# A change to a kernel

A Trainium2 kernel in raw Bass. Each change is traced through the code before it is run; then its result is given, and at the end why.

## The inputs

From the reference program:

~~~python
D_MODEL = 1024
BATCH = 1
SEQ = 512
DEPTH = 2
EXPAND = 2
D_INNER = EXPAND * D_MODEL
N_MEM = 256
EPS = 1e-6
NEG = -1e30
BIG = 1e30
POOL_WINDOWS = (2, 4, 8, 16)
POOL_WIDTH = 3 * D_INNER // 8
POOL_GROUP = POOL_WIDTH // len(POOL_WINDOWS)
RET_HEADS = 4
RET_DK = 128
RET_DV = 192
RET_CHUNK = 128
ROPE_BASE = 10000.0
MEM_HEADS = 4
MEM_DH = 128
MEM_WIDTH = MEM_HEADS * MEM_DH
NSA_HEADS = 12
NSA_KV = 2
NSA_HPG = NSA_HEADS // NSA_KV
NSA_DH = 128
CMP_BLOCK = 32
CMP_STRIDE = 16
CMP_HIDDEN = 256
SLC_BLOCK = 64
SLC_TOPK = 8
WINDOW = 512
NSA_QBLOCK = 32
REL_BUCKETS = 32
REL_MAX_DIST = 128
EVEN_SPLITS = (POOL_WIDTH, RET_HEADS * RET_DK, RET_HEADS * RET_DK, RET_HEADS * RET_DV, MEM_WIDTH, D_INNER)
ODD_SPLITS = (NSA_HEADS * NSA_DH,) + (NSA_KV * NSA_DH,) * 6 + (3 * NSA_HEADS, MEM_WIDTH, D_INNER)
EVEN_COLS = sum(EVEN_SPLITS)
ODD_COLS = sum(ODD_SPLITS)
DEPTH_2 = 1
FOURIER_WIDTH = D_MODEL // 2
FOURIER_GROUPS = 4
SSM_WIDTH = D_MODEL // 2
SSM_GROUP_CH = 16
def setup_inputs(seed=0):
    out = dict(first_inputs(seed))
    for name, value in second_inputs(seed + 1).items():
        if name != "x":
            out[name + "_2"] = value
    return out
def setup_inputs(seed=0):
    import zlib
    import numpy as np
    out = dict(_drawn_inputs(seed))
    spreads = {}
    factors = {'mem_norm_g': 5.456,
     'od_cmp_pe': 2.803,
     'od_cmp_b1': 46.024,
     'mix_norm_g_2': 2.912,
     'ssm_A_re_2': 64.0,
     'router_group_b_2': 15.666,
     'router_expert_b_2': 20.141,
     'final_norm_g_2': 8.107,
     'ssm_B_re_2': 2.764,
     'ssm_B_im_2': 2.688,
     'ssm_C_re_2': 2.878,
     'ssm_C_im_2': 2.97,
     'ffn_norm_g_2': 4.013}
    for name, (base, spread) in spreads.items():
        noise = np.random.default_rng([zlib.crc32(name.encode()), seed]).standard_normal(out[name].shape)
        drawn = base * np.exp(spread * noise) if base else spread * noise
        out[name] = __import__('jax').numpy.asarray(drawn.astype(out[name].dtype))
    for name, factor in factors.items():
        out[name] = (out[name] * factor).astype(out[name].dtype)
    return out
~~~

## The kernel

This version passes the check below. Parts that the changes do not touch are left out, as marked.

~~~python
from contextlib import ExitStack, contextmanager
import numpy as np
import concourse.bass as bass
from concourse import mybir
ALU = mybir.AluOpType
ACT = mybir.ActivationFunctionType
AX_X = mybir.AxisListType.X
F32 = mybir.dt.float32
F32R = mybir.dt.float32r
I32 = mybir.dt.int32
U32 = mybir.dt.uint32
P = 128
S = 512
NT = S // P
D = 1024
KD = D // P
EPS = 1e-6
BIG = 1e30
POOL_W, N_WIN = 768, 4
WINDOWS = (2, 4, 8, 16)
PG = POOL_W // N_WIN
PH = PG // 2
RH, RDK, RDV = 4, 128, 192
MH, MDH, N_MEM = 4, 128, 256
MT = N_MEM // P
D_IN = 2048
KI = D_IN // P
NH, NKV, DH = 12, 2, 128
HPG = NH // NKV
NCMP = 31
CMP_HID = 256
NBUCKET = 32
FW, FG = 512, 4
SG, SC, SN = 32, 16, 64
GP = SG // 2
L = 8
NCH = S // L
EG, EPG, NE = 8, 8, 64
DE = 512
KE = DE // P
SLOTS = 64
FOUR = 4
RUN = 4
XB = 15
NO_ROW = 2 * S
SLOT = 4096
RING, NRING = 0, 3
PIECE = 256
H0 = RING + NRING * SLOT
Y0 = H0 + 4096
U0 = Y0 + 8192
Z0 = U0 + 8192
C0 = Z0 + 17408
# ... lines 54 to 59 stand in the diff
    half = RDK // 2
    inv = np.float32(10000.0) ** (-np.arange(half, dtype=np.float32) / half)
    ang = (np.arange(S, dtype=np.float32)[:, None] * inv[None, :].astype(np.float32)).astype(np.float32)
    cos, sin = np.cos(ang.astype(np.float64)), np.sin(ang.astype(np.float64))
    sc = RDK ** -0.5
    rot = np.stack([cos * sc, sin * sc, cos, sin])
    c["rot"] = rot.reshape(4, NT, P, half).transpose(2, 0, 1, 3).reshape(P, -1).astype(np.float32)
    lg = np.log(1.0 - np.exp2(-5.0 - np.arange(RH)))
    diff = np.arange(S)[None, :] - np.arange(P)[:, None]
    dec = np.where(diff >= 0, np.exp(lg[:, None, None] * np.maximum(diff, 0)), 0.0)
    c["decay"] = dec.transpose(1, 0, 2).reshape(P, -1).astype(np.float32)
    s, t = np.arange(P)[:, None], np.arange(P)[None, :]
    band = []
    for w in WINDOWS:
        cur = ((t >= s) & (t - s < w)).astype(np.float64)
        first = cur / np.minimum(t + 1, w) - (s == t)
        prev = ((t + P - s) < w).astype(np.float64) / w
        band += [first, cur / w - (s == t), prev]
    c["band"] = np.stack(band).transpose(1, 0, 2).reshape(P, -1).astype(np.float32)
    def bucket(rel):
        n = np.maximum(rel, 0)
        nf = np.maximum(n, 1).astype(np.float32)
        large = 16 + (np.log(nf / np.float32(16)) / np.float32(np.log(8.0)) * np.float32(16)).astype(np.int32)
        return np.where(n < 16, n, np.minimum(large, 31))
    rel_n = np.arange(1024) - 512
    b, m = np.arange(16)[:, None], np.arange(64)[None, :]
    rel_c = (497 + b - 16 * m).reshape(-1)
    rel = np.concatenate([rel_n, rel_c])
    hot = np.zeros((NBUCKET + 1, 2048), np.float32)
    ok = rel >= 0
    hot[bucket(rel)[ok], np.nonzero(ok)[0]] = 1
    hot[NBUCKET, ~ok] = 1
    c["hot"] = hot
    c["from31"] = (np.arange(P) >= 31).astype(np.float32)[:, None]
    a = 2 * np.pi * np.outer(np.arange(S), np.arange(S)) / S
    half = np.concatenate([np.cos(a)[:, 0:S // 2 + 1], -np.sin(a)[:, 1:S // 2]], 1) / 256
    c["waves"] = half.reshape(NT, P, S).transpose(1, 0, 2).reshape(P, -1).astype(np.float32)
    a = 2 * np.pi * np.outer(np.arange(P), np.arange(P)) / P
    c["dft"] = np.concatenate([np.cos(a), np.sin(a)], 1).astype(np.float32)
    c["before"] = (s < t).astype(np.float32)
    c["row_code"] = (np.arange(P)[:, None] + P * np.arange(NT)[None, :] - NO_ROW).astype(np.float32)
    c["group_of"] = np.tile(np.arange(NE) // EPG, (P, 1)).astype(np.float32)
    c["iota"] = np.tile(np.arange(64, dtype=np.float32), (P, 1))
    return c
def view(k, off, *shape):
    n = int(np.prod(shape))
    ap = [t[:, off - lo:off - lo + n] for lo, hi, t in k.mem if lo <= off and off + n <= hi][0]
    if len(shape) == 2:
        return ap.rearrange("p (a b) -> p a b", a=shape[0])
    if len(shape) == 3:
        return ap.rearrange("p (a b c) -> p a b c", a=shape[0], b=shape[1])
    if len(shape) == 4:
        return ap.rearrange("p (a b c d) -> p a b c d", a=shape[0], b=shape[1], c=shape[2])
    return ap
# ... lines 114 to 132 left out
class Kernel:
    def __init__(self, nc, ctx, dram, out):
# ... lines 135 to 140 left out
        self.w_parts = nc.alloc_sbuf_tensor_at("w_parts", [P, 4 * KD * PIECE], F32R, offset=base + 4 * (RING + SLOT)
# ... lines 142 to 156 left out
        self.w_raw = nc.alloc_sbuf_tensor_at("w_raw", [P, 2 * KD * PIECE], F32, offset=base + 4 * RING).ap()
# ... lines 158 to 162 left out
        self.chunk_used = self.lasting_sem("chunk_used")
# ... lines 164 to 170 left out
        self.misc = C0 + 256
    def lasting_sem(self, name):
        return self.ctx.enter_context(self.nc.semaphore(name))
    def sem(self, name):
        s = self.nc.alloc_semaphore(name)
        self.phase_sems.append(s)
        return s
    @contextmanager
    def block(self):
        if self.now_open is None:
            self.now_open = ExitStack()
            self.current = self.now_open.enter_context(self.nc.Block(no_gpsimd_drain=True))
        yield self.current
    def close_block(self):
        self.now_open.close()
        self.now_open = None
    def end_phase(self):
        def clear(pool):
            self.nc.clear_and_free_semaphores(self.old_sems)
        if self.old_sems:
            self.current.gpsimd(clear)
        self.close_block()
        self.old_sems, self.phase_sems = self.phase_sems, []
    def clear_old(self):
        cleared = self.lasting_sem("old_semaphores_cleared")
        old, self.old_sems = self.old_sems, []
        with self.block() as block:
            @block.gpsimd
            def _(pool):
                self.nc.clear_and_free_semaphores(old)
                pool.sem_inc(cleared, 1)
            @block.sync
            def _(sp):
                sp.wait_ge(cleared, 1)
            @block.tensor
            def _(pe):
                pe.wait_ge(cleared, 1)
            @block.scalar
            def _(act):
                act.wait_ge(cleared, 1)
            @block.vector
            def _(dve):
                dve.wait_ge(cleared, 1)
    def link(self, eng, ins, which=None):
        c = which or self.dve_step
# ... lines 216 to 221 stand in the diff
    w = []
    def cols(phase, src, lo, n):
        w.append((phase, src.rearrange("(k p) n -> p k n", p=P)[:, :, lo:lo + n]))
    for layer in (d["ev_w_mem_kv"][0], d["od_w_mem_kv"][0]):
        for c in range(2):
            cols("mem_in", layer, 512 * c, 512)
    w.append(("mix_mid", d["w_fourier_out_2"][0].rearrange("(k p) n -> p k n", p=P)))
    w.append(("mix_mid", d["ssm_w_glu_2"][0].rearrange("(k p) n -> p k n", p=P)))
    w.append(("mix_mid", d["w_ssm_out_2"][0].rearrange("(k p) n -> p k n", p=P)))
    for c in range(2):
        cols("mix_out", d["w_out_2"][0], 512 * c, 512)
    return w
PHASES = ["mem_in", "even_in", "even_mix", "even_out", "odd_in", "nsa", "odd_out", "mix_in", "ssm", "mix_mid",
          "mix_out"]
SPLIT_PHASES = ("even_in", "even_out", "odd_in", "odd_out", "mix_in")
HALF = KD // 2
def column_blocks(*ranges):
    return [(what, lo + c, min(step, n - c), turned) for what, lo, n, step, turned in ranges
            for c in range(0, n, step)]
EVEN_IN = column_blocks(("za", 0, 768, 384, False), ("rq", 768, 512, 512, False), ("rk", 1280, 512, 512, False),
                 ("rv", 1792, 768, 384, False), ("xq", 2560, 512, 512, True), ("gate", 3072, 2048, 512, False))
ODD_IN = column_blocks(("gate", 3620, 512, 512, False), ("kcvc", 1536, 512, 512, True), ("q", 0, 1536, 512, True),
                ("xq", 3108, 512, 512, True), ("vwgl", 2816, 292, 292, False), ("gate", 5156, 512, 512, False),
                ("gate", 4132, 1024, 512, False))
ODD_LATE = (("ks", 2048, True), ("kw", 2560, True), ("vs", 2304, False))
LATE_W = NKV * DH
MIX_IN = column_blocks(("us", 512, 512, 512, False), ("uf", 0, 512, 512, True), ("gate", 1024, 2048, 512, False))
def load_weights(k, eng, phase, upto=None):
    at = PHASES.index(phase)
    while k.next_chunk < (len(k.chunks) if upto is None else upto):
        n = k.next_chunk
        use = PHASES.index(k.chunks[n][0])
        if (n >= NRING and PHASES.index(k.chunks[n - NRING][0]) > at
                or any(at <= PHASES.index(x) < use for x in SPLIT_PHASES)):
            return
        src = k.chunks[n][1]
        if n >= NRING:
            eng.wait_ge(k.chunk_used, {3: 2, 5: 4}.get(n, n - NRING + 1))
        a, b = src.shape[1], src.shape[2]
        eng.dma_start(view(k, k.slot(n), a, b), src).then_inc(k.w_loaded[n % NRING], 16)
        k.next_chunk += 1
def first_chunk(k, phase):
    return [i for i, c in enumerate(k.chunks) if c[0] == phase][0]
def wait_chunk(k, eng, n):
# ... lines 266 to 269 left out
        self.last, self.done, self.evac, self.place = last, done, evac, place
        self.bank = i % 8
def plan(table, first, row_tiles, on_act):
    groups, done, place = [], 0, {"act": 0, "dve": 0}
    base_col = {}
    for c, (what, lo, n, turned) in enumerate(table):
        base_col.setdefault(what, lo)
        tiles = n // P if turned else row_tiles
        for t in range(tiles):
# ... lines 279 to 282 left out
            groups.append(Group(len(groups), first + c, what, lo - base_col[what], n, turned, t, last, done, eng,
                                place[eng]))
    return groups
class Projection:
    def __init__(self, k, name, table, first, row_tiles, on_act, uT, n_tok):
        self.k, self.uT, self.n_tok = k, uT, n_tok
        self.groups = plan(table, first, row_tiles, on_act)
        self.group_done = k.sem(name + "_group_done")
        self.emptied = {"act": k.sem(name + "_emptied_by_act"), "dve": k.sem(name + "_emptied_by_dve")}
    def tensor(self, pe, between=None):
        k = self.k
        for g in self.groups:
# ... lines 295 to 301 left out
            w = view(k, k.slot(g.n), KD, g.width)
# ... lines 303 to 320 left out
class SplitProjection:
    def __init__(self, k, name, table, src, on_act=(), after=None, flip=0, by_tile=False):
        self.k, self.after, self.flip = k, after, flip
# ... lines 324 to 354 left out
    def sync(self, sp, begun=0):
# ... lines 356 to 361 left out
    def scalar_split(self, act, n):
        if n < len(self.table):
# ... lines 364 to 368 left out
            act.copy(self.part(n, 0), self.raw(n)).then_inc(self.high, 1)
# ... lines 370 to 374 left out
    def tensor(self, pe, guest=None, left=None, arrive=None, columns=None):
        k = self.k
        in_bank = {}
        for g in self.groups:
# ... lines 379 to 396 left out
            for kk in range(HALF):
# ... lines 398 to 400 left out
                for x, y in ((0, 0), (0, 1), (1, 0)):
                    first, last = ku == 0 and x + y == 0, ku == KD - 1 and x == 1
                    if g.turned:
                        mm = pe.matmul(out, w[x][:, kk, g.t * P:(g.t + 1) * P], u[:, y, ku, :], start=first, stop=last)
                    else:
                        mm = pe.matmul(out, u[:, x, ku, g.t * P:(g.t + 1) * P], w[y][:, kk, :], start=first, stop=last)
# ... lines 407 to 422 left out
        self.prior = prior
# ... lines 424 to 446 left out
        for kk in range(KD):
# ... lines 448 to 462 left out
        for kk in ks:
# ... lines 464 to 467 left out
        for kk in ks:
# ... lines 469 to 473 left out
        for kk in range(KD):
# ... lines 475 to 477 left out
class TileNorm:
# ... lines 479 to 494 left out
        order = [(0, 0), (0, 1), (1, 0), (1, 1), (2, 0), (3, 0), (2, 1), (3, 1)] if self.double else [
            (m, 0) for m in range(NT)]
# ... lines 497 to 507 left out
    def scalar_high(self, act, t):
        for j in range(2):
            act.wait_ge(self.turned, 2 * t + j + 1)
            act.copy(self.k.u_parts[:, 0, 4 * j:4 * j + 4, t * P:(t + 1) * P], self.bank(t, j)).then_inc(self.high, 1)
# ... lines 512 to 640 left out
def mem_in(k):
# ... lines 642 to 662 left out
    with k.block() as block:
        @block.sync
        def _(sp):
# ... lines 666 to 678 left out
            load_weights(k, sp, "mem_in", 2)
# ... lines 680 to 688 left out
            with nc.allow_non_contiguous_dma(reason="the first norm's gains, one per partition"):
                sp.dma_start(k.g_even, d["norm_g"][0].rearrange("(k p) -> p k", p=P)).then_inc(const_loaded, 16)
            load_weights(k, sp, "mem_in", 3)
# ... lines 692 to 694 left out
            load_weights(k, sp, "mem_in")
# ... lines 696 to 864 left out
def even_in(k):
# ... lines 866 to 885 left out
    no_rows, cleared, rows_zeroed = view(k, N0, D), k.sem("no_rows_set"), k.sem("rows_zeroed")
    with k.block() as block:
# ... lines 888 to 926 left out
        def _(act):
# ... lines 928 to 930 left out
            for g in pr.groups:
                if g.t == 0 and g.n:
                    pr.scalar_split(act, g.n + 1)
                if g.t == 0 and g.part and 1 <= g.block <= 4:
                    s, bank = g.block - 1, 4 * ((g.block + 1) % 2)
                    for i in range(4):
# ... lines 937 to 939 left out
                        act.copy(W1[i // 2][:, i % 2, :], k.ps[:, bank + i, :]).then_inc(w_out, 1)
# ... lines 941 to 1065 left out
def even_mix(k):
# ... lines 1067 to 1077 left out
    bn = view(k, k.misc + 1408, 2, NT, 6)
    mv = view(k, k.misc + 1456, 2, NT, 2)
    sd = view(k, k.misc + 1472, 2, NT, 3)
    ptmp = view(k, U0 + 6144, 2, PG)
    y = view(k, Y0, NT, D_IN)
    ma = MemAttention(k, "mem_e", 0, k.xqT, k.misc, k.misc + 1536)
# ... lines 1084 to 1094 left out
    with k.block() as block:
        @block.sync
        def _(sp):
# ... lines 1098 to 1101 left out
            load_weights(k, sp, "even_mix")
# ... lines 1103 to 1167 left out
        def _(act):
            for h in range(RH):
                act.wait_ge(turned, 2 * h + 1)
                act.copy(rqT[:, h, :], k.ps[:, 2 * h, :]).then_inc(copied_a, 1)
            def take_band(i):
# ... lines 1173 to 1175 left out
                act.copy(pooled[(i // 2) % 2][0:PH, i % 2, :], k.ps[0:PH, 3, :]).then_inc(pooled_by, 1)
# ... lines 1177 to 1264 left out
def out_projection(k, name, h_dram, spill, gains, loaded_ahead, split_ahead, table=False):
# ... lines 1266 to 1282 left out
    with k.block() as block:
# ... lines 1284 to 1323 left out
        def _(act):
            for n in range(KI // HALF):
                if n >= split_ahead:
                    pr.scalar_split(act, n)
                for kk in range(HALF * n, HALF * (n + 1)):
                    act.wait_ge(turned, kk + 1)
                    act.copy(parts[kk // KD][:, 0, kk % KD, :], k.ps[:, turned_bank(kk), :]).then_inc(high, 1)
# ... lines 1331 to 1357 left out
class LateColumns:
# ... lines 1359 to 1383 left out
    def scalar_split(self, act, j):
# ... lines 1385 to 1389 left out
        act.copy(self.part(j, 0), self.raw(j)).then_inc(self.high, 1)
# ... lines 1391 to 1416 left out
    def scalar_empty(self, act, i):
# ... lines 1418 to 1420 left out
        act.copy({"ks": k.ksT, "kw": k.kwT, "vs": k.vs}[what][:, t, :], self.bank(i)).then_inc(self.emptied, 1)
def odd_in(k):
# ... lines 1423 to 1436 left out
    raw, w2 = view(k, k.misc, CMP_HID), view(k, k.misc + 256, 2, 2, DH)
    b1, hid = view(k, k.misc + 768, 2, 2), view(k, k.misc + 772, 2, 2, NKV * NCMP)
# ... lines 1439 to 1450 left out
    with k.block() as block:
# ... lines 1452 to 1523 left out
        def _(act):
            for g in pr.groups:
# ... lines 1526 to 1542 left out
                if g.what == "vwgl":
                    act.copy(k.vw[:, g.t, :], bank[:, 0:256])
# ... lines 1545 to 1598 left out
def nsa(k):
# ... lines 1600 to 1603 left out
    y_cmp = [view(k, o, NH * DH) for o in (RING + 2048, RING + 8192, RING + 9728, H0 + 2560)]
    blocks = view(k, H0 + 1024, N_QUADS, QUAD * DH)
    pc = view(k, N0, NT, NH, 32)
    wide = view(k, N0 + 1536, NH, 56)
    pcT = view(k, N0 + 2208, NT, N_QUADS * P)
# ... lines 1609 to 1614 left out
    st = view(k, N0 + 3888, 4, 4, 2)
    c_low, c_sum, c_inv = (view(k, N0 + 3744 + 48 * i, NT, NH) for i in range(3))
    y = view(k, Y0, NT, D_IN)
    ma = MemAttention(k, "mem_o", 1, k.xqT, k.misc, k.misc + 1536, (2,), (4,))
# ... lines 1619 to 1638 left out
    with k.block() as block:
# ... lines 1640 to 1753 left out
        def _(act):
            def guest(u):
# ... lines 1756 to 1763 left out
                for use, at in c_at.items():
# ... lines 1765 to 1767 left out
                    if use[0] == "turn":
                        act.wait_ge(c_used, c_number(use))
                        act.copy(pcT[:, t, :], k.ps[:, c_bank(use), 0:N_QUADS * P]).then_inc(c_copied, 1)
                    elif use[0] == "mix":
                        if t == 0:
                            act.wait_ge(late.low, 2)
                        for q in range(N_QUADS):
                            act.wait_ge(c_used, c_number(("mix", t, q)))
                            act.copy(y_cmp[t][:, QUAD * DH * q:QUAD * DH * (q + 1)],
# ... lines 1777 to 1785 left out
            def take_turned(v):
# ... lines 1787 to 1790 left out
                act.copy(pT[v % 2][:, 0:w], k.ps[:, 4, 0:w]).then_inc(cop_a, 1)
# ... lines 1792 to 1873 left out
def mix_in(k):
# ... lines 1875 to 1881 left out
    KK = view(k, k.misc, 8, 15, SC)
    dD, dT = view(k, k.misc + 1920, SG, SC), view(k, k.misc + 2432, SG)
# ... lines 1884 to 1887 left out
    with k.block() as block:
# ... lines 1889 to 1892 left out
        def _(pool):
# ... lines 1894 to 1906 left out
            for b in range(4):
                pool.wait_ge(kk_ok, b + 1)
                pool.dma_start(k.kk_dram[:, 1920 * b:1920 * (b + 1)], view(k, k.misc, 1920)[0:SC]).then_inc(kk_st, 16)
# ... lines 1910 to 1923 left out
                            mm = pe.matmul(k.ps[0:SC, bank + 2 * dr + a, P * (g8 // 2):P * (g8 // 2 + 1)],
                                           Bb[half, ri, GP * dr + q, :],
                                           V[half, 2 * dr + ri, q, SC * dr:SC * dr + P], start=ri == 0, stop=ri == 1)
                mm.then_inc(k_mm, 1)
            def left(block):
                if 1 <= block <= 4:
                    pe.wait_ge(kk_ok, block)
            pr.tensor(pe, guest, left, lambda t, part: tail.tensor(pe, t, part))
        @block.scalar
        def _(act):
            for g in pr.groups:
                if g.t == 0 and g.n:
                    pr.scalar_split(act, g.n + 1)
                if g.ends and g.evac == "act":
                    pr.wait_group(act, g)
                    act.activation(y[:, g.t, g.col:g.col + g.width], k.ps[:, g.bank, 0:g.width],
                                   ACT.Sigmoid).then_inc(pr.emptied["act"], 1)
        @block.vector
        def _(dve):
            for g in pr.groups:
                if g.t == 0 and g.n:
                    pr.vector_split(dve, g.n + 1)
                if g.n == 1 and g.t == 0:
                    dve.wait_ge(small, 32)
                    k.link(dve, dve.tensor_tensor(dD[0:SC], spread(dT[0:SC, :], 2, SC),
                                                  spread(k.ident[0:SC, 0:SC], 1, SG), ALU.mult))
                if g.t == 0 and g.part and 1 <= g.block <= 4:
                    b, bank = g.block - 1, 4 * ((g.block + 1) % 2)
                    dve.wait_ge(k_mm, b + 1)
                    if b:
                        dve.wait_ge(kk_st, 16 * b)
                    f, back = (k.ps[0:SC, bank + 2 * dr:bank + 2 * dr + 2, :].rearrange("p a (q s) -> p a q s", q=4)
                               for dr in range(2))
                    by_a = KK[0:SC].rearrange("p (q a) s c -> p a q (s c)", a=2)
                    k.link(dve, dve.tensor_copy(by_a[:, :, :, SC * (L - 1):], f))
                    k.link(dve, dve.tensor_copy(by_a[:, :, :, 0:SC * (L - 1)], back[:, :, :, 0:SC * (L - 1)]))
                    lag0 = by_a[:, :, :, SC * (L - 1):SC * L]
                    k.link(dve, dve.tensor_tensor(lag0, lag0, back[:, :, :, SC * (L - 1):], ALU.add))
                    dve.tensor_tensor(KK[0:SC, :, L - 1, :], KK[0:SC, :, L - 1, :], dD[0:SC, 8 * b:8 * b + 8, :],
                                      ALU.add).then_inc(kk_ok, 1)
                if g.ends and g.evac == "dve":
                    pr.wait_group(dve, g)
                    dst = k.ufT[:, g.col // P + g.t, :] if g.turned else us[:, g.t, g.col:g.col + g.width]
                    dve.tensor_copy(dst, k.ps[:, g.bank, 0:S if g.turned else g.width]).then_inc(pr.emptied["dve"], 1)
# ... lines 1968 to 1974 stand in the diff
    SH = view(k, spare, 2, GP, NCH)
    W1 = [view(k, U0 + 4096 * dr, GP, 2, P) for dr in range(2)]
# ... lines 1977 to 1983 stand in the diff
    tmpS = view(k, Z0 + 4096, GP, NCH)
    R = view(k, Z0 + 7168, GP, NCH)
    Uc = view(k, k.misc, SG, NCH)
    dk = view(k, k.misc + 2048, 2 * GP)
    Hs = view(k, H0, 2 * 2, GP, NCH)
    (dk_in, u_by_g, u_T, u_out, s_ok, s_free, h_ok, t_in, t_used, y_mm, y_a, y_v, y_st) = (
        k.sem("ssm_" + n) for n in
        ("decay_loaded", "u_by_group", "u_turned", "u_copied", "s_done", "s_read", "states", "t_loaded", "t_used",
         "y_done", "y_copied_act", "y_copied_dve", "y_stored"))
    w_in = [k.sem(f"ssm_w_loaded{dr}") for dr in range(2)]
    dft_in, waves_in, fa_mm, fa_a, ft_mm, cs_a, ft_ok = (
        k.sem("four_" + n) for n in ("dft_loaded", "waves_loaded", "channels_done", "channels_copied", "tokens_done",
                                     "halves_copied", "joined"))
    k.four_halves_copied, k.four_joined = cs_a, ft_ok
    def y_bank(b, a):
        v = ysb[0:NCH].rearrange("p i (q a c) -> p i q a c", a=2, c=SC)
        return v[:, :, 4 * b:4 * b + 4, a, :]
    def y_sum(b, a):
        return k.ps[NCH * a:NCH * (a + 1), 4 + b, :].rearrange("p (g i c) -> p i g c", g=4, i=L)
    with k.block() as block:
        @block.gpsimd
        def _(pool):
            for b in range(4):
                pool.tensor_copy(u2g[0:NCH, 8 * b:8 * b + 8, :, :],
                                 u2[0:NCH, :, 8 * b:8 * b + 8, :].rearrange("p j g c -> p g j c")).then_inc(u_by_g, 1)
        @block.sync
        def _(sp):
            sp.dma_start(view(k, U0, 4096), k.w1_dram[:, 0:4096]).then_inc(w_in[0], 16)
            sp.dma_start(dk, k.keep_dram[:, 2176:2208]).then_inc(dk_in, 16)
            sp.dma_start(view(k, U0 + 4096, 4096), k.w1_dram[:, 4096:8192]).then_inc(w_in[1], 16)
            sp.dma_start(dft, d["dft"]).then_inc(dft_in, 16)
            sp.dma_start(waves, d["waves"].rearrange("p (m t) -> p m t", m=NT)).then_inc(waves_in, 16)
# ... lines 2016 to 2021 stand in the diff
            load_weights(k, sp, "ssm")
            sp.wait_ge(y_a, 4)
            sp.wait_ge(y_v, 4)
            sp.dma_start(k.ys_dram.rearrange("(c j) n -> c j n", j=L), ysb[0:NCH]).then_inc(y_st, 16)
            sp.wait_ge(y_st, 16)
        @block.tensor
        def _(pe):
            for g in range(SG):
                if g % 8 == 0:
                    pe.wait_ge(u_by_g, g // 8 + 1)
                t = pe.transpose(k.ps[:, g // 8, NCH * (g % 8):NCH * (g % 8 + 1)],
                                 u2g[0:NCH, g, :, :].rearrange("p j c -> p (j c)"), k.ident[0:NCH, 0:NCH])
                if g % 8 == 7:
                    t.then_inc(u_T, 1)
            pe.wait_ge(u_out, 4)
            for dr in range(2):
                pe.wait_ge(w_in[dr], 16)
                for ri in range(2):
                    for q in range(GP):
                        for a in range(2):
                            mm = pe.matmul(k.ps[SN * a:SN * (a + 1), 4 * dr + 2 * ri + q // 8, NCH * (q % 8):NCH * (q % 8 + 1)],
                                           W1[dr][:, q, ri, SN * a:SN * (a + 1)], Uc[:, 2 * q + a, :], start=True, stop=True)
                mm.then_inc(s_ok, 1)
            pe.wait_ge(s_free, 1)
            pe.wait_ge(dft_in, 16)
            for m in range(NT):
                if m >= 2:
                    pe.wait_ge(fa_a, 2 * (m - 1))
                for g in range(FG):
                    mm = pe.matmul(k.ps[:, 2 * (m % 2) + g // 2, 256 * (g % 2):256 * (g % 2) + 256],
                                   k.ufT[:, g, m * P:(m + 1) * P], dft, start=True, stop=True)
                    if g % 2:
                        mm.then_inc(fa_mm, 1)
            pe.wait_ge(fa_a, 2 * NT)
            pe.wait_ge(waves_in, 16)
            for g in range(FG):
                for ri, cols in enumerate((slice(0, S // 2 + 1), slice(S // 2 + 1, S))):
                    for m in range(NT):
                        mm = pe.matmul(k.ps[:, g, cols], FA[:, m, ri, g, :], waves[:, m, cols], start=m == 0,
                                       stop=m == NT - 1)
                mm.then_inc(ft_mm, 1)
            pe.wait_ge(t_in, 16 * L)
            pe.wait_ge(s_free, 2)
            for dr in range(2):
                pe.wait_ge(h_ok, dr + 1)
                for q in range(GP):
                    o = [k.ps[NCH * a:NCH * (a + 1), 4 + q // 4, P * (q % 4):P * (q % 4 + 1)] for a in range(2)]
                    if dr == 0:
                        for a in range(2):
                            pe.matmul(o[a], Uc[:, 2 * q + a, :], T[:, 2 * q + a, :], start=q % 4 == 0, stop=False)
                    v0 = SC * (1 - dr)
                    for ri in range(2):
                        for a in range(2):
                            half = slice(SN * a, SN * (a + 1))
                            mm = pe.matmul(o[a], Hs[half, 2 * dr + ri, q, :], V[half, 2 * dr + ri, q, v0:v0 + P],
                                           start=False, stop=dr == 1 and ri == 1 and q % 4 == 3)
                    if dr == 1 and q % 4 == 3:
                        mm.then_inc(y_mm, 1)
                if dr == 0:
                    mm.then_inc(t_used, 1)
        @block.scalar
        def _(act):
            for b in range(4):
                act.wait_ge(u_T, b + 1)
                act.copy(Uc[:, 8 * b:8 * b + 8, :], k.ps[:, b, :].rearrange("p (g c) -> p g c", g=8)).then_inc(u_out, 1)
            for m in range(NT):
                for half in range(2):
                    act.wait_ge(fa_mm, 2 * m + half + 1)
                    act.copy(FA[:, m, :, 2 * half:2 * half + 2, :], k.ps[:, 2 * (m % 2) + half, :]
                             .rearrange("p (g r c) -> p r g c", g=2, r=2)).then_inc(fa_a, 1)
# ... lines 2092 to 2106 stand in the diff
                k.link(dve, dve.tensor_tensor(o, a, b, op))
            dve.wait_ge(dk_in, 16)
            for dr in range(2):
                q = slice(GP * dr, GP * (dr + 1))
                e_re, e_im = E[:, 0, q, :], E[:, 1, q, :]
                k.link(dve, dve.tensor_copy(R, spread(dk[:, q], 2, NCH)))
                k.link(dve, dve.memset(R[:, :, 0:1], 0.0))
                dve.wait_ge(s_ok, dr + 1)
                s_re, s_im = (k.ps[:, 4 * dr + 2 * ri:4 * dr + 2 * ri + 2, :].rearrange("p b (q c) -> p (b q) c", c=NCH)
                              for ri in range(2))
                if dr:
                    s_re, s_im = backwards(s_re), backwards(s_im)
                tt(SH[:, 0, :, :], s_re, e_re, ALU.mult)
                tt(tmpS, s_im, e_im, ALU.mult)
                tt(SH[:, 0, :, :], SH[:, 0, :, :], tmpS, ALU.add)
                tt(SH[:, 1, :, :], s_im, e_re, ALU.mult)
                tt(tmpS, s_re, e_im, ALU.mult)
                dve.sem_inc(s_free, 1)
                tt(SH[:, 1, :, :], SH[:, 1, :, :], tmpS, ALU.subtract)
                for ri in range(2):
                    flat = SH[:, ri, :, :].rearrange("p q c -> p (q c)")
                    k.link(dve, dve.tensor_tensor_scan(flat, R.rearrange("p q c -> p (q c)"), flat, 0.0, ALU.mult,
                                                       ALU.add))
                hs = [Hs[:, 2 * dr + ri, :, :] for ri in range(2)]
                m = NCH - 1
                dst = [backwards(x[:, :, 0:m]) if dr else x[:, :, 1:NCH] for x in hs]
                cmul(k, dve, *dst, SH[:, 0, :, 0:m], SH[:, 1, :, 0:m], e_re[:, :, 0:m], e_im[:, :, 0:m], tmpS[:, :, 0:m])
                z = slice(NCH - 1, NCH) if dr else slice(0, 1)
                dve.memset(hs[0][:, :, z], 0.0)
                dve.memset(hs[1][:, :, z], 0.0).then_inc(h_ok, 1)
            dve.wait_ge(cs_a, FG)
            even, odd = CS[:, :, 1:S // 2], CS[:, :, S // 2 + 1:S]
            dve.tensor_tensor(k.FT[:, :, 1:S // 2], even, odd, ALU.add)
            dve.tensor_tensor(backwards(k.FT[:, :, S // 2 + 1:S]), even, odd, ALU.subtract)
            dve.tensor_copy(k.FT[:, :, 0:S // 2 + 1:S // 2], CS[:, :, 0:S // 2 + 1:S // 2]).then_inc(ft_ok, 1)
class SplitOut:
    def __init__(self, k, first):
        self.k, self.first = k, first
        self.raw = [view(k, k.slot(first + n), KD, 512) for n in range(2)]
        self.parts = [(rounded(k, f"out_w{n}_high", o, KD, 512), rounded(k, f"out_w{n}_low", k.slot(first + n), KD, 512))
                      for n, o in enumerate((Z0, RING + SLOT))]
        self.high, self.low = ([k.lasting_sem(f"out_w{n}_{what}") for n in range(2)] for what in ("high", "low"))
    def scalar(self, act, n):
        wait_chunk(self.k, act, self.first + n)
        for j in range(4):
            at = slice(2 * j, 2 * j + 2)
            act.copy(self.parts[n][0][:, at, :], self.raw[n][:, at, :]).then_inc(self.high[n], 1)
# ... lines 2154 to 2158 left out
class MergedTurn:
# ... lines 2160 to 2175 left out
    def scalar(self, act, m):
        for j in range(2):
            act.wait_ge(self.turned, 2 * m + j + 1)
            act.copy(self.high[:, 4 * j:4 * j + 4, m * P:(m + 1) * P], self.bank(m, j)).then_inc(self.high_ready, 1)
# ... lines 2180 to 2185 left out
def mix_mid(k):
# ... lines 2187 to 2193 left out
    first = first_chunk(k, "mix_mid")
    raw = [view(k, k.slot(first + i), 4, n) for i, n in enumerate((D, 512, D))]
    w4, w5, w6 = ((rounded(k, f"mid_w{i}_high", o, 4, n), rounded(k, f"mid_w{i}_low", k.slot(first + i), 4, n))
                  for i, (o, n) in enumerate(((Z0 + 2048, D), (k.slot(first + 1) + 2048, 512), (Z0 + 8192, D))))
# ... lines 2198 to 2200 left out
    (ys_in, ys_T, gy_ok, glu_mm, sig_ok, sg_ok, f_mm, f_ok, p_mm, p_ok, w4_high, w4_low, w5_high, w5_low, w6_high,
     w6_low, ft_high, ft_low, gy_high, gy_low, sg_high, sg_low) = (
        k.sem("mid_" + n) for n in ("ys_loaded", "ys_turned", "gelu", "glu_done", "sigmoid", "gated", "four_done",
                                    "four_gated", "proj_done", "merged", "four_w_high", "four_w_low", "glu_w_high",
                                    "glu_w_low", "proj_w_high", "proj_w_low", "four_high", "four_low", "gelu_high",
# ... lines 2206 to 2210 left out
    with k.block() as block:
        @block.sync
        def _(sp):
            sp.dma_start(ys, k.ys_dram.rearrange("(m p) n -> p m n", p=P)).then_inc(ys_in, 16)
            load_weights(k, sp, "mix_mid")
# ... lines 2216 to 2224 left out
                        pe.wait_ge(w4_low, kk + 1)
                    for x, z in three:
                        mm = pe.matmul(k.ps[:, b % 4, :], ft[x][:, kk, m * P:(m + 1) * P],
                                       w4[z][:, kk, 512 * n:512 * n + 512], start=kk == 0 and x + z == 0,
                                       stop=kk == 3 and x == 1)
                mm.then_inc(f_mm, 1)
            pe.wait_ge(k.four_halves_copied, FG)
            for b in range(4):
                four(b)
            pe.wait_ge(ys_in, 16)
            for c in range(4):
                for m in range(NT):
                    t = pe.transpose(k.ps[:, 4 + c, m * P:(m + 1) * P], ys[:, m, c * P:(c + 1) * P], k.ident)
                t.then_inc(ys_T, 1)
            for b in range(4, 6):
                four(b)
            pe.wait_ge(w5_low, 1)
            pe.wait_ge(gy_low, 4)
            for c in range(4):
                for kk in range(4):
                    for x, z in three:
                        mm = pe.matmul(k.ps[:, 4 + c, :], w5[x][:, kk, c * P:(c + 1) * P], gy[z][:, kk, :],
                                       start=kk == 0 and x + z == 0, stop=kk == 3 and x == 1)
                mm.then_inc(glu_mm, 1)
            for b in range(6, 8):
                four(b)
            for b, (m, n) in enumerate(blocks):
                if b < 4:
                    pe.wait_ge(f_ok, b + 5)
                for kk in range(4):
                    if b == 0:
                        pe.wait_ge(w6_low, kk + 1)
                        pe.wait_ge(sg_low, kk + 1)
                    for x, z in three:
                        mm = pe.matmul(k.ps[:, b, :], sg[x][:, kk, m * P:(m + 1) * P],
                                       w6[z][:, kk, 512 * n:512 * n + 512], start=kk == 0 and x + z == 0,
                                       stop=kk == 3 and x == 1)
                if b == 0:
                    mm.then_inc(k.chunk_used, 2)
                else:
                    mm.then_inc(p_mm if b < 7 else k.chunk_used, 1)
                if b in (3, 5):
                    k.merged_turn.tensor(pe, (b - 3) // 2)
        @block.scalar
# ... lines 2269 to 2277 stand in the diff
            for c in range(4):
                act.wait_ge(ys_T, c + 1)
                act.activation(gyT[:, c, :], k.ps[:, 4 + c, :], ACT.Gelu_apprx_tanh).then_inc(gy_ok, 1)
            for c in range(4):
                act.wait_ge(gy_ok, c + 1)
                act.copy(gy[0][:, c, :], gyT[:, c, :]).then_inc(gy_high, 1)
            wait_chunk(k, act, first + 2)
            for kk in range(4):
                act.copy(w6[0][:, kk, :], raw[2][:, kk, :]).then_inc(w6_high, 1)
            for c in range(4):
                act.wait_ge(glu_mm, c + 1)
                act.activation(sig[:, c, :], k.ps[:, 4 + c, :], ACT.Sigmoid).then_inc(sig_ok, 1)
                act.wait_ge(sg_ok, c + 1)
                act.copy(sg[0][:, c, :], sgT[:, c, :]).then_inc(sg_high, 1)
            k.split_out.scalar(act, 0)
            k.merged_turn.scalar(act, 0)
            k.merged_turn.scalar(act, 1)
        @block.vector
        def _(dve):
            def gate_four(b):
                m, n = blocks[b]
                dve.wait_ge(f_mm, b + 1)
                dve.tensor_tensor(k.merged[:, m, 512 * n:512 * n + 512], k.ps[:, b % 4, :],
                                  y[:, m, 512 * n:512 * n + 512], ALU.mult).then_inc(f_ok, 1)
            dve.wait_ge(ft_high, 1)
# ... lines 2303 to 2313 stand in the diff
                gate_four(b)
            for c in range(4):
                dve.wait_ge(gy_high, c + 1)
                dve.tensor_tensor(gy[1][:, c, :], gyT[:, c, :], gy[0][:, c, :].bitcast(F32), ALU.subtract
                                  ).then_inc(gy_low, 1)
            for kk in range(4):
                dve.wait_ge(w6_high, kk + 1)
                dve.tensor_tensor(w6[1][:, kk, :], raw[2][:, kk, :], w6[0][:, kk, :].bitcast(F32), ALU.subtract
                                  ).then_inc(w6_low, 1)
            for b in range(4, 6):
                gate_four(b)
            for c in range(4):
                dve.wait_ge(sig_ok, c + 1)
                dve.tensor_tensor(sgT[:, c, :], sig[:, c, :], gyT[:, c, :], ALU.mult).then_inc(sg_ok, 1)
                dve.wait_ge(sg_high, c + 1)
                dve.tensor_tensor(sg[1][:, c, :], sgT[:, c, :], sg[0][:, c, :].bitcast(F32), ALU.subtract
                                  ).then_inc(sg_low, 1)
            for b in range(6, 8):
                gate_four(b)
            dve.wait_ge(f_ok, 8)
            for b, (m, n) in enumerate(blocks):
                if b == 0:
                    dve.wait_ge(k.chunk_used, first + 2)
                elif b < 7:
                    dve.wait_ge(p_mm, b)
                else:
                    dve.wait_ge(k.chunk_used, first + 3)
                dst = k.merged[:, m, 512 * n:512 * n + 512]
                k.link(dve, dve.tensor_tensor(tmp[:, b % 2, :], k.ps[:, b, :],
                                              y[:, m, D + 512 * n:D + 512 * n + 512], ALU.mult))
                dve.tensor_tensor(dst, dst, tmp[:, b % 2, :], ALU.add).then_inc(p_ok, 1)
                if b == 3:
                    k.split_out.vector(dve, 0, 0)
                    k.split_out.vector(dve, 0, 1)
                elif b == 4:
                    k.split_out.vector(dve, 0, 2)
                elif b == 5:
                    k.merged_turn.vector(dve, 0)
                    k.split_out.vector(dve, 0, 3)
                elif b == 6:
                    k.merged_turn.vector(dve, 1)
            dve.wait_ge(p_ok, 8)
HOMES = (Y0, Y0 + SLOT, N0, U0, U0 + SLOT, RING + 2 * SLOT, RING, RING + SLOT, H0, Z0 + 12288)
N_HOMES = len(HOMES)
def expert_source(k, e, i):
# ... lines 2359 to 2371 left out
def load_expert_part(k, eng, n):
    pair, r = divmod(n, 6)
    home = view(k, HOMES[n % N_HOMES], SLOT)
# ... lines 2375 to 2378 left out
    else:
        eng.dma_start(home[:, 0:SLOT // 2], source[:, 0:SLOT // 2]).then_inc(sem, 16)
def load_second_half(k, eng, n):
    home = view(k, HOMES[n % N_HOMES], SLOT)
    source = expert_source(k, expert_at(2 * (n // 6) + n % 6 - 4), 2)
    eng.dma_start(home[:, SLOT // 2:], source[:, SLOT // 2:]).then_inc(k.second_half[n % 2], 16)
# ... lines 2385 to 2389 left out
def mix_out(k):
# ... lines 2391 to 2393 left out
    hT = [view(k, o, KD, P) for o in (Z0 + 9216, k.misc)]
# ... lines 2395 to 2410 left out
    before = view(k, R0 + 744, P)
# ... lines 2412 to 2422 left out
    first = first_chunk(k, "mix_out")
# ... lines 2424 to 2436 left out
    with k.block() as block:
        @block.sync
        def _(sp):
# ... lines 2440 to 2453 left out
            load_weights(k, sp, "mix_out")
# ... lines 2455 to 2457 left out
            sp.wait_ge(k.chunk_used, first + 1)
            load_expert_part(k, sp, 5)
            sp.wait_ge(k.chunk_used, first + 2)
# ... lines 2461 to 2564 left out
        def _(act):
# ... lines 2566 to 2569 left out
            for m in range(NT):
# ... lines 2571 to 2580 left out
                act.copy(hT[m % 2][:, 4:8, :], k.ps[:, turn_banks[m][1], :].rearrange("p (k s) -> p k s", k=4)
                         ).then_inc(hT_act, 1)
                act.wait_ge(gained, m + 1)
                act.copy(k.hn_parts[:, 0, m, :, :], hn[:, m, :, :]).then_inc(hn_high, 1)
# ... lines 2585 to 2589 left out
        def _(dve):
            def tt(o, a, b, op):
                k.link(dve, dve.tensor_tensor(o, a, b, op))
            def add(n, m):
                if m < NT - 1:
                    dve.wait_ge(bank, (NT - 1) * n + m + 1)
                else:
                    dve.wait_ge(k.chunk_used, first + n + 1)
# ... lines 2598 to 2683 left out
class Route:
    def __init__(self, k):
        self.k = k
        t = k.misc + 1536
# ... lines 2688 to 2727 left out
def moe(k):
    nc, ps = k.nc, k.ps
    xT, count_out = k.xT, k.sem("moe_count_copied")
    t = k.misc
# ... lines 2732 to 2746 left out
    last = Finish(k, up_done, y_done, rows_ready, stored)
    with k.block() as block:
# ... lines 2749 to 2868 left out
        def _(act):
            def rows(pair):
                if pair >= STORES:
                    act.wait_ge(stored[pair % STORES], 16 * (pair // STORES))
                for c in range(2):
                    act.wait_ge((y_half, y_done)[c], pair + 1)
                    act.copy(yn[:, pair % STORES, 512 * c:512 * (c + 1)], ps[:, ROWS + c, :]).then_inc(rows_ready, 1)
# ... lines 2876 to 2945 left out
class MoreBlocks:
    AT = 4 * 9 + 3
    FIRST_PART = 125
    def __init__(self, k, y_done, rows_ready, stored, aT_ready, x_ready, placed):
# ... lines 2950 to 2964 left out
        self.to, self.at = view(k, t + 3728, 1), view(k, t + 3736, 1)
        self.yn = view(k, k.misc, D)
        self.homes = [view(k, RING + SLOT * i, *((KD, DE) if i < 2 else (KE, D))) for i in range(3)]
# ... lines 2968 to 3089 left out
    def scalar(self, act):
        k, ps, yn = self.k, self.k.ps, self.yn
        def step(b):
# ... lines 3093 to 3096 left out
            act.copy(yn[0:SLOTS], ps[0:SLOTS, 5:7, :].rearrange("p b n -> p (b n)")).then_inc(self.rows_ready, 1)
# ... lines 3098 to 3114 left out
class Finish:
    def __init__(self, k, up_done, y_done, rows_ready, stored):
        self.k, self.up_done, self.y_done, self.rows_ready, self.moe_stored = k, up_done, y_done, rows_ready, stored
        self.x3 = view(k, N0, NT, D)
        self.rows = [view(k, U0 + SLOT * c, NT, D) for c in range(2)]
        t = RING + 2 * SLOT
# ... lines 3121 to 3184 left out
    def weigh_picks(self, dve):
        k = self.k
        wsel = self.wsel
        first = expert_at(NE - 2)
        step = expert_at(NE - 1) - first
        is_second = k.slot_table[:, 1, :, first:first + step + 1:step].bitcast(F32)
# ... lines 3191 to 3229 left out
def program(nc, dram, out, stop=None):
    with ExitStack() as ctx:
# ... lines 3232 to 3244 left out
        for f in STAGES:
            f(k)
            if f not in (moe, even_out, odd_in, odd_out, ssm, mix_mid, mix_out):
# ... lines 3248 to 3258 left out
STAGES = [mem_in, even_in, even_mix, even_out, odd_in, nsa, odd_out, mix_in, ssm, mix_mid, mix_out, moe]
# ... lines 3260 to 3281 left out
~~~

## The check

Each version is built for the chip and then run in the instruction-level simulator with its race detector on. The run must end, and the outputs must be finite and agree with the reference within bounds. A version can fail by a data race, a semaphore race, a deadlock, NaN or inf, wrong values, a read of memory that it has not written, or a refusal by the build. The simulator fills memory that was never written with NaN and refuses most reads of bytes that still belong to an earlier tile.

## Change 1, to the kernel above

~~~diff
--- before.py
+++ after.py
@@ -54,6 +54,7 @@
 N0 = C0 + 2520
 TOTAL = N0 + SLOT
 ROUTE = Z0 + 16640
+FOURIER_CHUNK = 4
 def shape_constants():
     c = {}
     c["ident"] = np.eye(P, dtype=np.float32)
@@ -216,6 +217,8 @@
         c.inc(ins)
         eng.wait_ge(c.sem, c.n)
     def slot(self, n):
+        if n == FOURIER_CHUNK:
+            return N0
         return RING + (1 if n == 3 else (n + (n >= 4)) % NRING) * SLOT
 def weight_chunks(k):
     d = k.d
@@ -1968,7 +1971,7 @@
 def ssm(k):
     nc, d = k.nc, k.d
     first = first_chunk(k, "mix_mid")
-    spare, lent = k.slot(first), k.slot(first + 2)
+    spare, lent = RING + 2 * SLOT, k.slot(first + 2)
     V = view(k, V0, 2 * 2, GP, (L + 1) * SC)
     u2 = view(k, H0, L, SG, SC)
     u2g = view(k, spare, SG, L, SC)
@@ -1977,7 +1980,7 @@
     ysb = view(k, U0, L, 512)
     T = view(k, lent, SG, P)
     FA = view(k, U0 + 4096, NT, 2, FG, P)
-    waves, dft = view(k, k.slot(first + 1) + 2048, NT, S), view(k, k.misc + 2080, 2 * P)
+    waves, dft = view(k, k.slot(first + 1) + 2048, NT, S), view(k, k.slot(first + 1), 2 * P)
     CS = view(k, spare + 2048, FG, S)
     k.FT = view(k, Z0, FG, S)
     E = view(k, Z0, 2, 2 * GP, NCH)
@@ -2016,6 +2019,7 @@
             kk = k.kk_dram.rearrange("c (g s) -> c g s", g=SG)
             for j in range(L):
                 sp.dma_start(T[SC * j:SC * (j + 1), :, :], kk[:, :, SC * (L - 1 - j):SC * (2 * L - 1 - j)]).then_inc(t_in, 16)
+            load_weights(k, sp, "ssm", first + 1)
             sp.wait_ge(ft_ok, 1)
             load_weights(k, sp, "ssm", first + 2)
             sp.wait_ge(t_used, 1)
@@ -2092,15 +2096,13 @@
             for g in range(FG):
                 act.wait_ge(ft_mm, g + 1)
                 act.copy(CS[:, g, :], k.ps[:, g, :]).then_inc(cs_a, 1)
-        def last_sums(act):
-            for b in range(4):
-                act.wait_ge(y_mm, b + 1)
-                act.copy(y_bank(b, 0), y_sum(b, 0)).then_inc(y_a, 1)
-        def last_sums_by_dve(dve):
-            for b in range(4):
-                dve.wait_ge(y_mm, b + 1)
-                dve.tensor_copy(y_bank(b, 1), y_sum(b, 1)).then_inc(y_v, 1)
-        k.last_sums, k.last_sums_by_dve = last_sums, last_sums_by_dve
+        def last_sum(act, b):
+            act.wait_ge(y_mm, b + 1)
+            act.copy(y_bank(b, 0), y_sum(b, 0)).then_inc(y_a, 1)
+        def last_sum_by_dve(dve, b):
+            dve.wait_ge(y_mm, b + 1)
+            dve.tensor_copy(y_bank(b, 1), y_sum(b, 1)).then_inc(y_v, 1)
+        k.last_sum, k.last_sum_by_dve = last_sum, last_sum_by_dve
         @block.vector
         def _(dve):
             def tt(o, a, b, op):
@@ -2269,9 +2271,9 @@
         def _(act):
             act.wait_ge(k.four_joined, 1)
             act.copy(ft[0], k.FT).then_inc(ft_high, 1)
-            k.last_sums(act)
             wait_chunk(k, act, first)
             for kk in range(4):
+                k.last_sum(act, kk)
                 act.copy(w4[0][:, kk, :], raw[0][:, kk, :]).then_inc(w4_high, 1)
             wait_chunk(k, act, first + 1)
             act.copy(w5[0], raw[1]).then_inc(w5_high, 1)
@@ -2303,11 +2305,15 @@
             for kk in range(4):
                 dve.tensor_tensor(ft[1][:, kk, :], k.FT[:, kk, :], ft[0][:, kk, :].bitcast(F32), ALU.subtract
                                   ).then_inc(ft_low, 1)
-            k.last_sums_by_dve(dve)
-            for kk in range(4):
+            def four_low(kk):
                 dve.wait_ge(w4_high, kk + 1)
                 dve.tensor_tensor(w4[1][:, kk, :], raw[0][:, kk, :], w4[0][:, kk, :].bitcast(F32), ALU.subtract
                                   ).then_inc(w4_low, 1)
+            k.last_sum_by_dve(dve, 0)
+            for kk in range(3):
+                k.last_sum_by_dve(dve, kk + 1)
+                four_low(kk)
+            four_low(3)
             dve.wait_ge(w5_high, 1)
             dve.tensor_tensor(w5[1], raw[1], w5[0].bitcast(F32), ALU.subtract).then_inc(w5_low, 1)
             for b in range(4):
~~~

### Trace

1. Hunks in order.
- `FOURIER_CHUNK = 4` is a new constant.
- `slot(4)` returns `N0` instead of ring slot 2.
- `spare` is fixed at `RING + 2 * SLOT`; `lent` is unchanged.
- `dft` moves from `k.misc + 2080` to `k.slot(first + 1)`.
- SP in `ssm` gets `load_weights(k, sp, "ssm", first + 1)` before its wait on `ft_ok`.
- `last_sums` becomes per-bank `last_sum(act, b)` and `last_sum_by_dve(dve, b)`, touching PSUM banks 4 to 7, `ysb`, `y_mm`, `y_a` and `y_v`.
- ACT in `mix_mid` puts one sum before each `w4` high copy.
- DVE puts one sum before each `w4` low subtract, one bank ahead.

2. Is chunk 4 the Fourier weight? The list has two layers times two columns for `mem_in`, so chunks 0 to 3. `mix_mid` has 4 (`w_fourier_out_2`), 5 (`ssm_w_glu_2`) and 6 (`w_ssm_out_2`); `mix_out` has 7 and 8. So `first` is 4 and the constant agrees. Other slots: 5 gives (5+1)%3 = 0, 6 gives 1, 7 gives 2, 8 gives 0. The old slot of 4 was 5%3 = 2, so `spare` keeps its address.

3. Does the chunk fit at `N0`? Its view is 4 by 1024 = 4096 words, and `TOTAL = N0 + SLOT` with `SLOT = 4096`. It ends exactly at `TOTAL`. `HOMES` already views `N0` at `SLOT` words, so `view` finds a region.

4. Why `dft` moved: `misc` is `C0 + 256`, so the old `dft` covered `C0+2336` to `C0+2592`, and `N0` is `C0+2520`. It would have shared 72 words with the new chunk 4. The new place is `RING` to `RING+256`, and `waves` starts at `RING+2048`, so the two are disjoint. What remains at `misc` is `Uc` (2048 words) and `dk` (32), ending at `C0+2336`, below `N0`.

5. Who else touches `RING` to `RING+256`? `w_raw` covers `RING` to `RING+4096` and belongs to the split projections, the last of them in `mix_in`. `mix_in` is not in the list of stages that skip the branch in `program`; the branch's body is left out, but `waves` is loaded into that same `w_raw` range at the start of `ssm`, unguarded by any `ssm` wait, and `W1` likewise goes into `U0`. The stage change therefore has to order both. The next writer is chunk 5, 2048 words at `RING`. It is issued by `load_weights(k, sp, "ssm", first + 2)` after `sp.wait_ge(ft_ok, 1)`. `ft_ok` follows `cs_a` 4, which follows `ft_mm` 4, and PE issued those after the `dft` matmuls; matmuls complete in program order by the Trainium skill's TensorE page. The reads of `dft` are finished when chunk 5 starts.

6. Does the early load run, and only for chunk 4? With `upto` = 5 and `next_chunk` = 4: `PHASES.index(k.chunks[1][0])` is 0, not above 8, and no split phase lies in 8 to below 9. It waits on `chunk_used` at 4−3+1 = 2, long met after `mem_in`. Then `next_chunk` = 5 ends the loop. An earlier load of chunk 4 cannot occur, because from any phase up to `mix_in` a split phase lies before `mix_mid` and the function returns. The second call loads 5 (waiting for 4), the third loads 6 and stops at 7 because `chunks[4]` is in phase 9 above 8. The semaphore is `w_loaded[1]`, as before.

7. Is the order of later loads still safe? Chunk 7 goes to `RING+2*SLOT`, waiting for `chunk_used` 5. The count is 4 after `mem_in`, and the next increment is 2, on the b = 0 projection matmul. So it starts after all eight `four` calls. That range last held `u2g`, `SH` and `CS`; SP itself waited on `ft_ok`, which DVE raises after reading `CS`. Chunk 8 waits for 6, met by the same matmul.

8. Who reuses `N0` after chunk 4? The `w4` low part is rounded at `k.slot(first)`, now `N0`, and PE reads it up to `four(7)`. Part 2 of the experts has `HOMES[2]` = `N0`. The loads seen are on SP in `mix_out`, behind the `chunk_used` wait of 6 for chunk 8, hence after `four(7)`. The issuing line of part 2 is left out.

9. Is `N0` busy in `ssm` or `mix_mid`? Every printed view of `ssm` is at `H0`, `U0`, `Z0`, `V0`, the ring or `misc`. The printed uses of `N0` are in `even_in`, `nsa` and `Finish`, none of them in these stages. The homes of `ys`, `gyT`, `sig`, `ft`, `gy`, `sg`, `tmp` and `k.merged` are left out. No printed line puts any of them at `N0`; this stays the open point.

10. Can `w4` high now be written too early? It covers `Z0+2048` to `Z0+6144`, and its first write waits only for `y_mm` 1 instead of 4. Earlier tenants there include `E` (`Z0` to +4096) and `tmpS` (+4096 to +5120), read by DVE. ACT has already waited on `k.four_joined`, raised by DVE's last `ssm` instruction, on a queue that is FIFO, and PE needs `h_ok` 2 before `y_mm` 1. `V` is still read by PE for banks 5 to 7. Where is `V`? The value of `V0` is left out, but `V` takes 9216 words and is live beside `E`, `tmpS` and `R` (+7168 to +8192). Starting between +5120 and +6144 would run through `R`, so it cannot reach into `w4` high. `Z0+8192` fits it exactly, ending at `C0`. `k.FT` ends at `Z0+2048`.

11. Does `w6` high at `Z0+8192` still come after the reads of `V`? ACT copies it after the kk loop, which has waited for `y_mm` 4. It does.

12. Deadlock on the reordered waits. ACT: wait for chunk 4, then for kk = 0: `y_mm` 1, sum, `w4_high` 1; to kk = 3: `y_mm` 4, `w4_high` 4. DVE: sum 0; kk = 0: `y_mm` 2, sum 1, wait `w4_high` 1; kk = 2: `y_mm` 4, sum 3, `w4_high` 3; lastly `four_low(3)` waits `w4_high` 4. PE issues all four `y_mm` before `four(0)` and waits on nothing from these loops until then. `t_in` comes from DMAs issued before the new load. Chunk 4 needs only `chunk_used` 2. No cycle forms.

13. PSUM: `y_sum(b, 0)` is on partitions 0 to 63 and `y_sum(b, 1)` on 64 to 127, different quadrants of bank 4+b. PE meanwhile writes later banks; banks 4 to 7 are overwritten by PE's transposes only after `ys_in`, hence after `y_a` 4, `y_v` 4 and the store. Counts `y_a` and `y_v` still reach 4 each. `four` uses banks 0 to 3 behind `four_halves_copied`.

14. Names: `k.last_sum` and `k.last_sum_by_dve` are set in `ssm` before `mix_mid` builds. In that printed code no reference to the old names is left. `four_low` as a local function collides with no printed semaphore variable; the semaphore is `ft_low`.

15. Weighing: no printed line yields a fault. The riskiest access is chunk 4's early DMA into `N0`; moving `dft` off those 72 words closes the only printed overlap. The second is the earlier `w4` high write, closed by `act.wait_ge(k.four_joined, 1)`. The residue is an unprinted `mix_mid` view at `N0`. The forecast is a pass.

Verdict before the run: it passes the check (chance of passing: 83 in 100).

### Result

The version passed the check. It also gave the right result on a Trainium2 chip.

## Why change 1 passed

A near version failed with a data race:

~~~text
RaceCondition: Single-core race (core 0)
WRITE(mem_c) without proper synchronization with prior op WRITE(mem_c) that updates four_dft_loaded to 16, but this WRITE only waited on four_dft_loaded >= 0 since its last clear or decrement (4 increments before that are not counted). Both are SDMA packets (numbered per (queue, engine) ring, over the whole run, in the order their producers registered them): prior is packets on HWDGE queue of SP (qSPDynamicHW) engines 0,1,2,3,4,5,6,7,8,9,10,11,12,13,14,15 (#150 on engine 0); current is packets on HWDGE queue of SP (qSPDynamicHW) engines 0,1,2,3,4,5,6,7,8,9,10,11,12,13,14,15 (#160 on engine 0): [cut]
[cut]
~~~

From that version to this one:

~~~diff
--- before.py
+++ after.py
@@ -1981,5 +1981,5 @@
     T = view(k, lent, SG, P)
     FA = view(k, U0 + 4096, NT, 2, FG, P)
-    waves, dft = view(k, k.slot(first + 1) + 2048, NT, S), view(k, k.misc + 2080, 2 * P)
+    waves, dft = view(k, k.slot(first + 1) + 2048, NT, S), view(k, k.slot(first + 1), 2 * P)
     CS = view(k, spare + 2048, FG, S)
     k.FT = view(k, Z0, FG, S)
~~~

The weakest place is the new early load. `slot(4)` now returns `N0`, and `load_weights(k, sp, "ssm", first + 1)` starts chunk 4 there before SP waits on `ft_ok`. `C0` words settle the layout. `misc` is `C0 + 256`, so the old `dft`, 256 words at `k.misc + 2080`, spans `C0+2336` to `C0+2592`, while `N0` is `C0+2520`. They share 72 words.

`dft = view(k, k.slot(first + 1), 2 * P)` keeps the version right: `dft` moves to `RING`, below `waves` at `RING+2048`. The next load there, chunk 5, starts only after `sp.wait_ge(ft_ok, 1)`, which follows the matmuls that read `dft`.

The near version differs only in that line. Its message names two SP DMA writes: the prior updates `four_dft_loaded`, the current waited on it for 0. It prints no addresses, but the current write is likely chunk 4: after `dft` SP issues `waves`, eight `T` loads, then chunk 4, which would make #150 and #160 ten apart if each DMA counts one per engine.

The deciding rule is the Trainium skill's: two DMAs on one queue that write the same bytes are not ordered by the queue; the completion semaphore orders them. The message agrees. No chip run of the near version is given; this one gave the right result on a chip.

The trace in hindsight. Step 4 decided it: it found the 72 shared words and why `dft` moved; step 5 closed the new place through `ft_ok`. One false step. Step 9 says "The printed uses of `N0` are in `even_in`, `nsa` and `Finish`"; `HOMES` also lists `N0`, as step 8 itself states, for the expert loads. The conclusion for `ssm` and `mix_mid` survives, since the expert loads printed come later.

Step 5 rested the order after `mix_in` on left-out lines of `program`; step 8 left open who issues expert part 2; step 9 left open unprinted `mix_mid` views at `N0`. The pass and the correct chip result show no fault from these in the runs made.

To carry over. When a weight load is moved earlier into a new home, add up in words every buffer still live there, including small constants whose views run past the start of the next region. A buffer loaded on the same SP DMA queue needs a semaphore wait before another load writes over it, or a disjoint place.
